# A change to a kernel

A Trainium2 kernel in Tile. Each change is traced through the code before it is run; then its result is given, and at the end why.

## The inputs

From the reference program:

~~~python
D_MODEL = 2048
BATCH = 1
SEQ = 256
DEPTH = 2
N_A_LAYERS = DEPTH // 2
N_B_LAYERS = DEPTH - N_A_LAYERS
RMS_EPS = 1e-6
ROPE_BASE = 10000.0
RET_HEADS = 8
RET_QK_DIM = D_MODEL // RET_HEADS
RET_V_DIM = 2 * D_MODEL // RET_HEADS
RET_CHUNK = 128
MLA_HEADS = D_MODEL // 128
MLA_NOPE_DIM = 128
MLA_ROPE_DIM = 64
MLA_V_DIM = 128
MLA_KV_RANK = 512
MLA_Q_RANK = 3 * MLA_KV_RANK
ATTN_BLOCK = 128
D_FF = 4 * D_MODEL
kernel_name = "yoco_retention_mla_hybrid"
_drawn_inputs = setup_inputs
def setup_inputs(seed: int = 0) -> dict:
    key = jax.random.key(seed)
    ks = jax.random.split(key, 24)
    f32 = jnp.float32
    out_gain = (2.0 * DEPTH) ** -0.5
    def w(k, shape, fan_in, gain=1.0):
        return jax.random.normal(k, shape, f32) * (gain * fan_in ** -0.5)
    def g(k, shape):
        return 1.0 + 0.02 * jax.random.normal(k, shape, f32)
    nA, nB = N_A_LAYERS, N_B_LAYERS
    ret_in_width = 2 * RET_HEADS * RET_QK_DIM + 2 * RET_HEADS * RET_V_DIM
    x = jax.random.normal(ks[0], (BATCH, SEQ, D_MODEL), f32)
    offset = jax.random.randint(ks[1], (BATCH, 1), 0, 1024, dtype=jnp.int32)
    positions = offset + jnp.arange(SEQ, dtype=jnp.int32)[None, :]
    return {
        "x": x,
        "positions": positions,
        "norm_mix": g(ks[2], (DEPTH, D_MODEL)),
        "norm_mlp": g(ks[3], (DEPTH, D_MODEL)),
        "ret_w_in": w(ks[4], (nA, D_MODEL, ret_in_width), D_MODEL),
        "ret_w_out": w(ks[5], (nA, RET_HEADS * RET_V_DIM, D_MODEL), RET_HEADS * RET_V_DIM, out_gain),
        "kv_norm_in": g(ks[6], (D_MODEL,)),
        "mla_w_kv_down": w(ks[7], (D_MODEL, MLA_KV_RANK + MLA_ROPE_DIM), D_MODEL),
        "mla_kv_norm": g(ks[8], (MLA_KV_RANK,)),
        "mla_w_kv_up": w(ks[9], (MLA_KV_RANK, MLA_HEADS * (MLA_NOPE_DIM + MLA_V_DIM)), MLA_KV_RANK),
        "mla_k_nope_norm": g(ks[10], (MLA_NOPE_DIM,)),
        "mla_k_pe_norm": g(ks[11], (MLA_ROPE_DIM,)),
        "mla_w_dq": w(ks[12], (nB, D_MODEL, MLA_Q_RANK), D_MODEL),
        "mla_q_norm": g(ks[13], (nB, MLA_Q_RANK)),
        "mla_w_uq": w(ks[14], (nB, MLA_Q_RANK, MLA_HEADS * (MLA_NOPE_DIM + MLA_ROPE_DIM)), MLA_Q_RANK),
        "mla_q_nope_norm": g(ks[15], (nB, MLA_NOPE_DIM)),
        "mla_q_pe_norm": g(ks[16], (nB, MLA_ROPE_DIM)),
        "mla_w_o": w(ks[17], (nB, MLA_HEADS * MLA_V_DIM, D_MODEL), MLA_HEADS * MLA_V_DIM, out_gain),
        "mlp_w1": w(ks[18], (DEPTH, D_MODEL, D_FF), D_MODEL),
        "mlp_w2": w(ks[19], (DEPTH, D_FF, D_MODEL), D_FF, out_gain),
    }
def setup_inputs(seed=0):
    import zlib
    import numpy as np
    out = dict(_drawn_inputs(seed))
    spreads = {}
    factors = {'norm_mix': 4.4,
     'norm_mlp': 3.551,
     'kv_norm_in': 8.0,
     'mla_kv_norm': 8.0,
     'mla_k_nope_norm': 8.0,
     'mla_k_pe_norm': 8.0,
     'mla_q_norm': 8.0,
     'mla_q_nope_norm': 8.0,
     'mla_q_pe_norm': 8.0}
    for name, (base, spread) in spreads.items():
        noise = np.random.default_rng([zlib.crc32(name.encode()), seed]).standard_normal(out[name].shape)
        drawn = base * np.exp(spread * noise) if base else spread * noise
        out[name] = jnp.asarray(drawn.astype(out[name].dtype))
    for name, factor in factors.items():
        out[name] = (out[name] * factor).astype(out[name].dtype)
    return out
~~~

## The kernel

This version passes the check below. Parts that the changes do not touch are left out, as marked.

~~~python
import itertools
import math
from contextlib import ExitStack
import numpy as np
import concourse.bass as bass
import concourse.tile as tile
from concourse import mybir
from concourse._compat import with_exitstack
F32 = mybir.dt.float32
F32R = mybir.dt.float32r
BF16 = mybir.dt.bfloat16
I32 = mybir.dt.int32
AF = mybir.ActivationFunctionType
ALU = mybir.AluOpType
AX = mybir.AxisListType
PSUM = bass.MemoryType.PSUM
class Firsts:
    def __init__(self, pairs):
        self.pairs = pairs
    def __len__(self):
        return len(self.pairs)
    def __getitem__(self, i):
        return self.pairs[i][0]
P = 128
NT = 2
S = NT * P
D = 2048
KD = D // P
NB = 4
EPS = 1e-6
RH, RDK, RDV = 8, 256, 512
NOPE, ROPE, MV, KVR, QR = 128, 64, 128, 512, 1536
KV_NBS, Q_NB = (320, 256), 384
GROUPS = (4, 4, 4, 4)
SEVEN = (3, 5, 7)
QUERY, FOUR = (3, 4, 6, 7), (3, 5, 6, 7)
PI = math.pi
G_MIX0, G_MLP0, G_KV, G_MIX1, G_MLP1 = 0, 16, 32, 48, 64
G_CKV, G_CQ, G_KN, G_QN, G_ALL = 80, 84, 96, 97, 98
C_INVR, C_INVM, C_MASK, C_ID, C_ALL = 0, 128, 160, 544, 672
MAGIC = 1.5 * 2.0**23
MAGIC_HI = 1.5 * 2.0**35
def _pi_parts():
    two_pi = 2 * PI
    c1 = round(two_pi * 2**9) / 2**9
    c2 = round((two_pi - c1) * 2**23) / 2**23
    return c1, c2, two_pi - c1 - c2
@with_exitstack
def yoco(ctx: ExitStack, tc: tile.TileContext, a):
    nc = tc.nc
    pool = ctx.enter_context(tc.tile_pool(name="sb", bufs=1))
    psum = ctx.enter_context(tc.tile_pool(name="ps", bufs=1, space=PSUM))
    def f2k(shape, name, dtype=F32):
        return pool.tile([P, *shape], dtype, tag="f2k", bufs=14, name=name)
    def small(w, name):
        return pool.tile([P, w], F32, tag="small", bufs=36, name=name)
    def shaped(t, shape):
        v = t[:, : math.prod(shape)]
        return v.rearrange("p (a b) -> p a b", a=shape[0]) if len(shape) == 2 else v
    def bank(tag, shape, name):
        t = psum.tile([P, 512], F32, tag=tag, bufs=4 if tag == "acc" else 2, name=name)
        return shaped(t, shape)
    def two_banks(name):
        return psum.tile([P, 2, 512], F32, tag="at", bufs=1, name=name)
    def act_tile(name, dtype=F32R):
        return pool.tile([P, 2, 2, S], dtype, tag="act", bufs=24, name=name)
    queue = []
    clock, count = [0], itertools.count()
    def later(n, fn):
        queue.append((clock[0] + n, next(count), fn))
    def run_first():
        i = min(range(len(queue)), key=lambda i: queue[i][:2])
        due, _, fn = queue.pop(i)
        fn()
    def tick():
        clock[0] += 1
        while queue and min(q[0] for q in queue) <= clock[0]:
            run_first()
    def need(items, n):
        while len(items) < n:
            run_first()
    gains = pool.tile([P, G_ALL], F32, name="gains")
    cst = pool.tile([P, C_ALL], F32, name="cst")
    pos_i = pool.tile([P, NT], I32, name="pos_i")
    gpe = pool.tile([P, 2 * ROPE], F32, name="gpe")
# ... lines 86 to 88 left out
    neg_half = pool.tile([P, 16], F32, name="neg_half")
# ... lines 90 to 92 left out
    dram = ctx.enter_context(tc.tile_pool(name="dr", bufs=1, space=bass.MemoryType.DRAM))
    x_home = [[dram.tile([P, 512], F32, name=f"xh_{t}_{b}") for b in range(NB)] for t in range(NT)]
    x = [[None] * NB for t in range(NT)]
    def x_tiles(name):
        def bring(b):
            both = act_tile(f"x_{name}{b}", F32)
            for t in range(NT):
                x[t][b] = both[:, t].rearrange("p i s -> p (i s)")
                nc.gpsimd.dma_start(x[t][b], x_home[t][b])
        for b in range(NB):
            later(2 * b, lambda b=b: bring(b))
    def to_home(c, p):
        for j in range(2):
            for t in range(NT):
                for part in c[t][j]:
                    nc.gpsimd.dma_start(x_home[t][2 * p + j], part, accum_op=ALU.add)
    def into_x(done, c, p):
        for j in range(2):
            later(2 * j, lambda j=j: done(2 * p + j, [c[t][j] for t in range(NT)]))
    def gain(col):
        return gains[:, col : col + 1]
    def rstd(total, n, w, name):
        m = small(w, f"{name}_m")
        nc.gpsimd.tensor_scalar(m, total, 1.0 / n, EPS, op0=ALU.mult, op1=ALU.add)
        r = small(w, f"{name}_r")
        nc.gpsimd.tensor_tensor(r, m, neg_half[:, :w], op=ALU.pow)
        return r
    def rstds(total, sizes, name):
        w = total.free_size()
        m, r = small(w, f"{name}_m"), small(w, f"{name}_r")
        view = m.rearrange("p (t i h) -> p t i h", t=NT, i=len(sizes))
        for i, n in enumerate(sizes):
            nc.vector.tensor_scalar(view[:, :, i], total[:, :, i], 1.0 / n, EPS, op0=ALU.mult, op1=ALU.add)
        nc.gpsimd.tensor_tensor(r, m, neg_half[:, :w], op=ALU.pow)
        return r.rearrange("p (t i h) -> p t i h", t=NT, i=len(sizes))
    def square_sum(src, acc, name):
        junk = pool.tile([P, 512], BF16, tag="junk", bufs=1, name=f"{name}_sq")
        nc.scalar.activation(junk[:, : src.free_size()], src, AF.Square, accum_out=acc)
    def split(h, l, src, scale=None):
        if scale is None:
            nc.scalar.copy(h, src)
            return nc.vector.tensor_tensor(l, src, h.bitcast(F32), op=ALU.subtract)
        nc.scalar.activation(h, src, AF.Copy, scale=scale)
        return nc.vector.scalar_tensor_tensor(
            l, src, scale, h.bitcast(F32), op0=ALU.mult, op1=ALU.subtract
        )
    def split_act(v, src, scales=(None, None)):
        if scales == (None, None):
            split(v[:, :, 0], v[:, :, 1], src)
        else:
            for j in range(2):
                split(v[:, j, 0], v[:, j, 1], src[:, j], scales[j])
    def transposed(srcs, name):
        tp = bank("tp", [2, S], name)
        for j in range(2):
            for t in range(NT):
                nc.tensor.transpose(tp[:, j, t * P : (t + 1) * P], srcs(t, j), ident)
        return tp
    def stream(w, chunk, cols, name, use, done=None, before=None):
        raw = pool.tile([P, 2048], F32, tag="raw", bufs=3, name=f"{name}_raw")
# ... lines 153 to 155 left out
        for half in range(2):
            wh = pool.tile([P, 1024], F32R, tag="wh", bufs=5, name=f"{name}_wh{half}")
            wl = pool.tile([P, 1024], F32R, tag="wl", bufs=5, name=f"{name}_wl{half}")
            cuts = 1
            if before is not None:
                cuts = 1 if half else 2
                m = n // cuts
                for i in range(cuts):
# ... lines 164 to 174 left out
        tick()
    def piece(w, chunk, acc, act, g, nk, nb, name, before=None, done=None):
        if before is None:
            need(act, 2 * g + 2)
        def use(half, wh, wl):
            for j in range(2):
                k = g * 4 + half * 2 + j
                rh, rl = (v[:, j * nb : (j + 1) * nb] for v in (wh, wl))
                for t in range(NT):
                    ah, al = (act[k // 2][:, j, i, t * P : (t + 1) * P] for i in range(2))
                    nc.tensor.matmul(acc[t], ah, rh, start=k == 0, stop=False)
                    nc.tensor.matmul(acc[t], ah, rl, start=False, stop=False)
                    nc.tensor.matmul(acc[t], al, rh, start=False, stop=k == nk - 1)
        stream(
            w, chunk, 4 * nb, f"{name}{g}", use, done and (lambda: done(acc)),
            before and (lambda half: before(2 * g + half)),
        )
    def gemm_t(w, chunk0, act, nk, name, done):
        acc = accs(512, name)
        n = nk // 8
        for g in range(n):
            need(act, 4 * g + 4)
            def use(half, wh, wl):
                for j in range(4):
                    k = g * 8 + half * 4 + j
                    a = act[k // 2][:, k % 2]
                    for f in range(2):
                        cols = slice(j * 256 + f * P, j * 256 + (f + 1) * P)
                        def low():
                            nc.tensor.matmul(acc[f][:, 0:S], wl[:, cols], a[:, 0], start=False, stop=False)
# ... lines 205 to 209 left out
                        if k == 0:
                            low()
            stream(w, chunk0 + g, 2048, f"{name}{g}", use, (lambda: done(acc)) if g == n - 1 else None)
    def queued_behind(ins, before):
        tc.add_manual_dep(
            ins.ins, before.ins.name,
            mybir.DependencyInfo(mybir.DependencyClass.NoSync, mybir.DependencyReason.DATA), reason="order",
        )
    def quad(w, chunk, x, mm, name):
        raw = pool.tile([P, 2048], F32, tag="raw", bufs=3, name=f"{name}_raw")
        nc.sync.dma_start(raw, w[chunk])
        v, more = x
        def a(t, k):
            return [v[:, k, i, t * P : (t + 1) * P] for i in range(2)]
        def s(n):
            return [more[:, n // 2, i, n % 2 * P : (n % 2 + 1) * P] for i in range(2)]
        def parts(src, n, part, after=None):
            wh = pool.tile([P, 1024], F32R, tag="wh", bufs=5, name=f"{name}_wh{part}")
            wl = pool.tile([P, 1024], F32R, tag="wl", bufs=5, name=f"{name}_wl{part}")
            low = split(wh[:, : n * 512], wl[:, : n * 512], src)
            if after is not None:
                queued_behind(low, after)
            return [[i[:, j * 512 : (j + 1) * 512] for i in (wh, wl)] for j in range(n)]
# ... lines 233 to 244 left out
        u = [pool.tile([P, 2, 512], F32, tag="us", bufs=2, name=f"{name}_u{i}") for i in range(2)]
# ... lines 246 to 261 left out
        mm("p7", s(0), u3)
    def gemm_pair(w, chunk0, act, kinds, name, done):
        made = {}
        total, count = {}, {}
        for seven in kinds:
            for key in ("c11", "c12", "c21"):
                total[key] = total.get(key, 0) + (1 if seven else 2)
            for key in ("p1", "p5", "p6", "p7") if seven else ("c22", "c22"):
                total[key] = total.get(key, 0) + 1
        def get(key):
            if key not in made:
                if key in ("p6", "p7"):
                    both = two_banks(f"{name}_p67")
                    made["p6"], made["p7"] = both[:, 0], both[:, 1]
                else:
                    made[key] = bank("tp" if key[0] == "p" else "acc", [512], f"{name}_{key}")
            return made[key]
        def mm(key, lhs, rhs):
            dst, n = get(key), count.get(key, 0)
            count[key] = n + 1
            (ah, al), (bh, bl) = lhs, rhs
            nc.tensor.matmul(dst, ah, bh, start=n == 0, stop=False)
            nc.tensor.matmul(dst, ah, bl, start=False, stop=False)
            nc.tensor.matmul(dst, al, bh, start=False, stop=n == total[key] - 1)
        for i in range(len(kinds)):
            need(act, i + 1)
            v, more = act[i]
            quad(w, chunk0 + i, (v, more if kinds[i] else None), mm, f"{name}{i}")
            if i == len(kinds) - 1:
                queue.append((clock[0] + 1, -1, lambda: pair_out(made, name, done)))
            tick()
# ... lines 293 to 300 left out
        def rest():
            nc.vector.tensor_tensor(v, o["p5"], v, op=ALU.subtract)
            nc.vector.tensor_tensor(o["p5"], o["p5"], u, op=ALU.subtract)
            done([[(o["c11"], o["p1"]), (o["c12"], v)], [(o["c21"], u), (o["c22"], o["p5"])]])
        later(1, rest)
    def summed(c):
        for row in c:
            for block in row:
                nc.vector.tensor_tensor(block[0], block[0], block[1], op=ALU.add)
        return [[block[0] for block in row] for row in c]
    def with_sums(blocks, name):
        blocks = blocks.rearrange("p j (t n) -> p (j t) n", t=NT)
        sums = f2k([4, P], f"{name}_sum")
        nc.vector.tensor_tensor(sums[:, 0:2], blocks[:, 0:2], blocks[:, 1:4:2], op=ALU.subtract)
        nc.vector.tensor_tensor(sums[:, 2], sums[:, 1], blocks[:, 0], op=ALU.subtract)
        nc.vector.tensor_tensor(sums[:, 3], blocks[:, 2], sums[:, 2], op=ALU.add)
        more = act_tile(f"{name}_more")
        split_act(more, sums.rearrange("p (j t) n -> p j (t n)", j=2))
        return more
    def accs(nb, name):
        return [bank("acc", [nb], f"{name}_acc{t}") for t in range(NT)]
    def gemm(w, chunk0, act, nk, nb, name, done, before=None):
        acc = accs(nb, name)
        n = nk // 4
        for g in range(n - 1):
            piece(w, chunk0 + g, acc, act, g, nk, nb, name, before)
        last_piece(w, chunk0, acc, act, nk, nb, name, done, before)
    def last_piece(w, chunk0, acc, act, nk, nb, name, done, before=None):
        g = nk // 4 - 1
        piece(w, chunk0 + g, acc, act, g, nk, nb, name, before, done)
    def gemm_blocks(w, chunk_of, w_pair, act, nk, name, done):
        n = nk // 4
        parts = Firsts(act)
        first = [accs(512, f"{name}{b}") for b in range(2)]
        for b in range(2):
            for g in range(n - 1):
                need(act, 2 * g + 2)
                piece(w, chunk_of(b) + g, first[b], parts, g, nk, 512, f"{name}{b}")
        for b in range(2):
            need(act, 2 * n)
            last_piece(w, chunk_of(b), first[b], parts, nk, 512, f"{name}{b}", lambda acc, b=b: done(b, acc))
        gemm_pair(w_pair, 0, act, [k in FOUR for k in range(8)], f"{name}p", lambda c: into_x(done, c, 1))
    def x_block_t(blocks, b, g0s, outs, name, sums):
        for k2 in range(2):
            tp = transposed(
                lambda t, j: blocks[t][:, (2 * k2 + j) * P : (2 * k2 + j + 1) * P], f"{name}_tp{b}{k2}"
            )
            for g0, out in zip(g0s, outs):
                scales = [gain(g0 + b * 4 + k2 * 2 + j) for j in range(2)]
                v = act_tile(f"{name}{g0}_{b}{k2}")
# ... lines 351 to 353 left out
                elif 2 * b + k2 in sums:
# ... lines 355 to 357 left out
                    split_act(v, u)
                    out.append((v, with_sums(u, f"{name}{b}{k2}")))
                else:
                    split_act(v, tp, scales)
                    out.append((v, None))
    def x_rstd(ss, name):
        r = []
        for t in range(NT):
            tot = small(1, f"{name}_tot{t}")
            nc.vector.reduce_sum(tot, ss[t], axis=AX.X)
            r.append(rstd(tot, D, 1, f"{name}{t}"))
        return r
    def add_to_x(acc, b, ss, name):
        for t in range(NT):
            for part in acc[t] if isinstance(acc[t], tuple) else (acc[t],):
                nc.vector.tensor_tensor(x[t][b], part, x[t][b], op=ALU.add)
            if ss is not None:
                square_sum(x[t][b], ss[t][:, b : b + 1], f"{name}_{t}{b}")
    def into_next(ss, g0s, outs, r, name, sums=()):
        def done(b, acc):
            add_to_x(acc, b, ss, name)
            blocks = [x[t][b] for t in range(NT)]
            for t in range(NT):
                nc.gpsimd.dma_start(x_home[t][b], blocks[t])
            later(1, lambda: x_block_t(blocks, b, g0s, outs, name, sums))
            if b == NB - 1:
                r.extend(x_rstd(ss, name))
        return done
    c1, c2, c3 = _pi_parts()
    pos_f = pool.tile([P, NT], F32, name="pos_f")
    def sincos(inv, w, name):
        n = NT * w
        def f2k(shape, name):
            return shaped(act_tile(name, F32).rearrange("p j i s -> p (j i s)"), shape)
# ... lines 392 to 406 left out
        def less(dst, src, kk, c):
            nc.gpsimd.tensor_scalar(part, kk, c, None, op0=ALU.mult)
            nc.gpsimd.tensor_tensor(dst, src, part, op=ALU.subtract)
# ... lines 410 to 417 left out
        lim = 3.1415925
        nc.gpsimd.tensor_scalar(r, r, lim, -lim, op0=ALU.min, op1=ALU.max)
        def finish(zero):
            sc = f2k([2, n], f"{name}_sc")
            nc.scalar.activation(sc, r, AF.Sin, bias=zero)
            return sc.rearrange("p i (t w) -> p i t w", t=NT)
        return finish
    scale = (NOPE + ROPE) ** -0.5
    rope_tab = pool.tile([P, 2, S], F32, name="rope_tab")
    pe_tabs = [[pool.tile([P, 2, ROPE], F32, name=f"petab{t}{i}") for i in range(2)] for t in range(NT)]
    gqn = pool.tile([P, 1], F32, name="gqn")
    def mla_tables():
        sm = mla_sc[0](no_turn[0])
        for t in range(NT):
            for i, s in ((0, 1.0), (1, scale)):
                tab = pe_tabs[t][i]
                g = gpe[:, i * ROPE : (i + 1) * ROPE]
                for half in range(2):
                    cols = slice(half * 32, half * 32 + 32)
                    other = slice(32 - half * 32, 64 - half * 32)
                    nc.vector.scalar_tensor_tensor(
                        tab[:, 0, cols], sm[:, 1, t], s, g[:, cols], op0=ALU.mult, op1=ALU.mult
                    )
                    nc.vector.scalar_tensor_tensor(
                        tab[:, 1, cols], sm[:, 0, t], s * (2 * half - 1), g[:, other], op0=ALU.mult, op1=ALU.mult
                    )
    def ret_tables():
        nc.vector.tensor_copy(pos_f, pos_i)
        ret_sc.append(sincos(cst[:, C_INVR : C_INVR + 128], 128, "tr"))
    def scale_tables():
        r0.extend(x_rstd(ss0, "n0"))
        zero = small(1, "no_turn")
        nc.gpsimd.tensor_scalar(zero, r0[1], 0.0, None, op0=ALU.mult)
        no_turn.append(zero)
        sc = ret_sc[0](zero)
        scaled = f2k([2, NT, P], "tr_scaled")
        for t in range(NT):
            nc.vector.tensor_scalar(scaled[:, :, t], sc[:, :, t], r0[t], None, op0=ALU.mult)
        def turn():
            nc.scalar.copy(rope_tab, transposed(lambda t, j: scaled[:, j, t], "tr_tp"))
        later(2, turn)
    act0, sums0, r0, ret_sc, mla_sc, no_turn = [], [], [], [], [], []
    def first_inputs(c):
        t = f2k([2, S], f"x0t_{c}")
        nc.sync.dma_start(t, a["xt"][:, 2 * c : 2 * c + 2, :])
        v = act_tile(f"a0_{c}")
        split_act(v, t, [gain(G_MIX0 + 2 * c + j) for j in range(2)])
        act0.append(v)
        sums0.append(None)
        if c in FOUR:
            def sum_up():
                again = f2k([2, S], f"x0s_{c}")
                nc.sync.dma_start(again, a["xt"][:, 2 * c : 2 * c + 2, :])
                for j in range(2):
                    nc.scalar.activation(again[:, j], again[:, j], AF.Copy, scale=gain(G_MIX0 + 2 * c + j))
                sums0[c] = with_sums(again, f"a0s_{c}")
            later(9 + c, sum_up)
    ss0 = [small(NB, f"ss0_{t}") for t in range(NT)]
    def x_in(t, b):
        return a["x"][t * P : (t + 1) * P, b * 512 : (b + 1) * 512]
    def load_x(b):
        for t in range(NT):
            x0 = f2k([512], f"x0_{t}{b}")
            nc.sync.dma_start(x0, x_in(t, b))
            square_sum(x0, ss0[t][:, b : b + 1], f"n0_{t}{b}")
            nc.gpsimd.dma_start(x_home[t][b], x0)
    def start(half):
        first_inputs(half)
        if half == 3:
            nc.sync.dma_start(pos_i, a["pos"])
            nc.sync.dma_start(cst, a["cst"])
            nc.sync.dma_start(gpe, a["gpe"])
        if half == 5:
            ret_tables()
        if half == 7:
            for b in range(NB):
                later(2 + b, lambda b=b: load_x(b))
            later(6, scale_tables)
            later(12, lambda: mla_sc.append(sincos(cst[:, C_INVM : C_INVM + 32], 32, "tm")))
            later(20, mla_tables)
    def ret_rope(acc, out, name, wait):
        u = f2k([2, S], f"{name}_u")
        for i in range(2):
            nc.scalar.copy(u[:, i], acc[i][:, S:])
            nc.vector.tensor_tensor(u[:, i], acc[i][:, 0:S], u[:, i], op=ALU.add)
        def rotate():
            q = f2k([2, S], f"{name}_q")
            v = f2k([2, S], f"{name}_v")
            cos = rope_tab[:, 1].unsqueeze(1).to_broadcast([P, 2, S])
            nc.vector.tensor_tensor(q, u, cos, op=ALU.mult)
            for i in range(2):
                nc.vector.tensor_tensor(v[:, i], u[:, 1 - i], rope_tab[:, 0], op=ALU.mult)
            nc.vector.tensor_tensor(q[:, 0], q[:, 0], v[:, 0], op=ALU.subtract)
            nc.vector.tensor_tensor(q[:, 1], q[:, 1], v[:, 1], op=ALU.add)
            out.append(q)
        later(wait, rotate)
    def ret_scores(h, qk, out):
        dec = f2k([S], f"dec{h}")
        nc.sync.dma_start(dec, a["decay"][h])
        def go():
            q, k = qk
            sc = bank("tp", [3 * P], f"sc{h}")
            for m in range(NT):
                dst = sc[:, m * S : m * S + S - m * P]
                for j in range(2):
                    nc.tensor.matmul(dst, k[:, j, m * P : (m + 1) * P], q[:, j, m * P : S], start=j == 0, stop=j == 1)
            st = f2k([3 * P], f"st{h}")
            nc.vector.tensor_tensor(st[:, 0:S], sc[:, 0:S], dec, op=ALU.mult)
            nc.vector.tensor_tensor(st[:, S:], sc[:, S:], dec[:, 0:P], op=ALU.mult)
            sh = f2k([3 * P], f"sh{h}", F32R)
            sl = f2k([3 * P], f"sl{h}", F32R)
            split(sh, sl, st)
            out.extend((sh, sl))
        return go
    def ret_out(h, s, v, gate, y_act):
        o = two_banks(f"o{h}")
        ys = []
        for t in range(NT):
            for m in range(t + 1):
                lo = m * S + (t - m) * P
                sh, sl = (i[:, lo : lo + P] for i in s)
                vh, vl = v[m]
                nc.tensor.matmul(o[:, t], sh, vh, start=m == 0, stop=False)
                nc.tensor.matmul(o[:, t], sh, vl, start=False, stop=False)
                nc.tensor.matmul(o[:, t], sl, vh, start=False, stop=m == t)
        for t in range(NT):
            so = small(1, f"so{h}{t}")
            square_sum(o[:, t], so, f"o{h}{t}")
            ro = rstd(so, RDV, 1, f"o{h}{t}")
            y = f2k([512], f"y{h}{t}")
            nc.vector.scalar_tensor_tensor(y, o[:, t], ro, gate[t], op0=ALU.mult, op1=ALU.mult)
            ys.append(y)
        def turn():
            for k2 in range(2):
                tp = transposed(lambda t, j: ys[t][:, (2 * k2 + j) * P : (2 * k2 + j + 1) * P], f"ytp{h}{k2}")
                yt = act_tile(f"y{h}{k2}")
                more = None
                if len(y_act) in (SEVEN if h < RH // 2 else SEVEN[1:]):
                    u = f2k([2, S], f"yu{h}{k2}")
                    nc.scalar.copy(u, tp)
                    split_act(yt, u)
                    more = with_sums(u, f"y{h}{k2}")
                else:
                    split_act(yt, tp)
                y_act.append((yt, more))
        later(2, turn)
    ss = [small(NB, f"ss1_{t}") for t in range(NT)]
    act, r = [], []
    into_n1 = into_next(ss, [G_MLP0], [act], r, "n1", SEVEN)
    halves = [[], []]
    def ret_projected(h, qk, gate, v, s):
        wait = 0 if h else 8
        def keyed(acc):
            ret_rope(acc, qk, f"rk{h}", max(wait - 4, 0))
            later(max(wait - 4, 0) + (2 if h else 1), ret_scores(h, qk, s))
        gemm_t(a["ret_w_qk"], h * 2, act0, KD, f"rq{h}", lambda acc: ret_rope(acc, qk, f"rq{h}", max(wait - 2, 0)))
        gemm_t(a["ret_w_qk"], (RH + h) * 2, act0, KD, f"rk{h}", keyed)
    def ret_valued(src, h, s, v, gate):
        for t in range(NT):
            vh = f2k([512], f"vh{h}{t}", F32R)
            vl = f2k([512], f"vl{h}{t}", F32R)
            split(vh, vl, src[t], r0[t])
            v.append((vh, vl))
        later(1, lambda: ret_out(h, s, v, gate, halves[h // 4]))
    def ret_out_half(i):
        w = a["ret_w_out"]
        if i:
            x_tiles("ro")
        for p in range(2):
            first = SEVEN[1:] if i else SEVEN
            def done(c, p=p):
                into_x(into_n1, c, p) if i else to_home(c, p)
            gemm_pair(w, p * 16 + 8 * i, halves[i], [k in first for k in range(8)], f"ro{i}{p}", done)
    for h in range(RH):
        qk, gate, v, s = [], [], [], []
        if h == 0:
            def gated(acc, gate=gate):
                src = [f2k([512], f"gate_raw{t}") for t in range(NT)]
                for t in range(NT):
                    nc.scalar.copy(src[t], acc[t])
                def silu():
                    for t in range(NT):
                        g = f2k([512], f"gate0{t}")
                        nc.scalar.activation(g, src[t], AF.Silu, scale=r0[t])
                        gate.append(g)
                later(8, silu)
            gemm(a["ret_w_gv0"], 0, act0, KD, 512, "rg0", gated, start)
            ret_projected(h, qk, gate, v, s)
            gemm(
                a["ret_w_gv0"], 4, act0, KD, 512, "rv0",
                lambda acc, v=v, s=s, gate=gate: ret_valued(acc, 0, s, v, gate),
            )
            continue
        def paired(c, h=h, gate=gate, v=v, s=s):
            c = summed(c)
            for t in range(NT):
                nc.scalar.activation(c[t][0], c[t][0], AF.Silu, scale=r0[t])
                gate.append(c[t][0])
            ret_valued([c[t][1] for t in range(NT)], h, s, v, gate)
        ret_projected(h, qk, gate, v, s)
        if h == RH // 2:
            ret_out_half(0)
        need(r0, NT)
        while None in [sums0[k] for k in FOUR]:
            run_first()
        gemm_pair(a["ret_w_gv"], (h - 1) * 8, list(zip(act0, sums0)), [k in FOUR for k in range(8)], f"rp{h}", paired)
    ret_out_half(1)
    def mlp(layer, act, r, done):
        w1, w2 = a[f"mlp_w1_{layer}"], a[f"mlp_w2_{layer}"]
        f0 = 0
        for gi, nf in enumerate(GROUPS):
            hid, blocks = [], []
            kinds = [i in FOUR for i in range(2 * nf)]
            last = gi == len(GROUPS) - 1
            def up(c, p, hid=hid, blocks=blocks):
                need(r, NT)
                c = summed(c)
                for t in range(NT):
                    for i in range(2):
                        nc.scalar.activation(c[t][i], c[t][i], AF.Relu, scale=r[t])
                def turn(i):
                    for q in (2 * i, 2 * i + 1):
                        name = f"hid{layer}_{p}{q}"
                        tp = transposed(
                            lambda t, j: c[t][q // 2][:, (q % 2 * 2 + j) * P : (q % 2 * 2 + j + 1) * P], f"{name}_tp"
                        )
                        u = f2k([2, S], f"{name}_u")
                        nc.scalar.activation(u, tp, AF.Square)
                        v = act_tile(name)
                        split_act(v, u)
                        blocks.append((v, with_sums(u, name) if len(blocks) in FOUR else None))
                        hid.append(v)
                later(0, lambda: turn(0))
                later(1, lambda: turn(1))
            for p in range(f0 // 2, (f0 + nf) // 2):
                seven = SEVEN if p else SEVEN[1:]
                gemm_pair(
                    w1, p * 8, act, [i in seven for i in range(8)], f"u{layer}_{p}", lambda c, p=p, up=up: up(c, p)
                )
            if last:
                x_tiles(f"mlp{layer}")
            for p in range(2):
                if last and p:
                    for b in (2, 3):
                        need(hid, 2 * nf)
                        gemm(
                            a[f"mlp_w2t_{layer}"], (b - 2) * nf, hid, 4 * nf, 512, f"d{layer}_{gi}{b}",
                            lambda acc, b=b: done(b, acc),
                        )
                    continue
                def add(c, p=p, last=last):
                    into_x(done, c, p) if last else to_home(c, p)
                gemm_pair(w2, p * 32 + 2 * f0, blocks, kinds, f"d{layer}_{gi}{p}", add)
            f0 += nf
    ss = [small(NB, f"ss2_{t}") for t in range(NT)]
    act_kv, act_q, r2 = [], [], []
    mlp(0, act, r, into_next(ss, [G_KV, G_MIX1], [act_kv, act_q], r2, "n2", QUERY))
    need(r2, 2)
    def pe_rope(dst, u, src, t, i, heads):
        def tab(j, lo, n):
            return pe_tabs[t][i][:, j, lo : lo + n].unsqueeze(1).to_broadcast([P, heads, n])
        nc.vector.tensor_tensor(dst, src, tab(0, 0, 64), op=ALU.mult)
        nc.vector.tensor_tensor(u[:, :, 0:32], src[:, :, 32:64], tab(1, 0, 32), op=ALU.mult)
        nc.vector.tensor_tensor(u[:, :, 32:64], src[:, :, 0:32], tab(1, 32, 32), op=ALU.mult)
        nc.vector.tensor_tensor(dst, dst, u, op=ALU.add)
    down = [[], []]
    sck = [small(2, f"sck{t}") for t in range(NT)]
    rc, ckv = [], []
    kpe_t = pool.tile([P, 2, S], F32R, name="kpe_t")
    def downed(acc, b):
        for t in range(NT):
            d = f2k([KV_NBS[b]], f"down{t}{b}")
            nc.scalar.activation(d, acc[t], AF.Copy, scale=r2[t])
            down[t].append(d)
            square_sum(d[:, 0:S], sck[t][:, b : b + 1], f"ck{t}{b}")
        if b == 0:
            return
        kps = []
        for t in range(NT):
            tot = small(1, f"cktot{t}")
            nc.vector.reduce_sum(tot, sck[t], axis=AX.X)
            rc.append(rstd(tot, KVR, 1, f"ck{t}"))
            spe = small(1, f"spe{t}")
            raw = down[t][0][:, S:]
            square_sum(raw, spe, f"kpe{t}")
            rp = rstd(spe, ROPE, 1, f"kpe{t}")
            kp = f2k([2, 2, ROPE], f"kp{t}")
            nc.vector.tensor_scalar(kp[:, 1, 1], raw, rp, None, op0=ALU.mult)
            pe_rope(kp[:, 0, 0:1], kp[:, 1, 0:1], kp[:, 1, 1:2], t, 0, 1)
            parts = f2k([2, 2, ROPE], f"kpp{t}", F32R)
            for i in range(2):
                nc.scalar.copy(parts[:, 0, i], kp[:, 0, 0])
            nc.vector.tensor_tensor(parts[:, 1, 0], kp[:, 0, 0], parts[:, 0, 0].bitcast(F32), op=ALU.subtract)
            nc.vector.memset(parts[:, 1, 1].bitcast(F32), 0.0)
            kps.append(parts.bitcast(F32))
        def turn():
            tp = transposed(lambda t, j: kps[t][:, j].rearrange("p h c -> p (h c)"), "kpe_tp")
            nc.scalar.copy(kpe_t, tp)
            for k2 in range(2):
                tp = transposed(lambda t, j: down[t][k2][:, j * P : (j + 1) * P], f"ckvtp{k2}")
                v = act_tile(f"ckv{k2}")
                split_act(v, tp, [gain(G_CKV + 2 * k2 + j) for j in range(2)])
                ckv.append(v)
        later(2, turn)
    for b in range(2):
        gemm(a[f"mla_w_kv_down_{b}"], 0, act_kv, KD, KV_NBS[b], f"kd{b}", lambda acc, b=b: downed(acc, b))
    ssq = [small(3, f"ssq{t}") for t in range(NT)]
    cq, rq = [], []
# ... lines 726 to 736 left out
        def turn():
            for k2 in range(2):
                tp = transposed(lambda t, j: cqb[t][:, (2 * k2 + j) * P : (2 * k2 + j + 1) * P], f"cqtp{b}{k2}")
                v = act_tile(f"cq{b}{k2}")
                split_act(v, tp, [gain(G_CQ + b * 4 + 2 * k2 + j) for j in range(2)])
                cq.append(v)
        later(1, turn)
    def queried_pair(c):
        c = summed(c)
        for j in range(2):
            queried([c[t][j] for t in range(NT)], j)
    gemm_pair(a["mla_w_dqp"], 0, act_q, [k in QUERY for k in range(8)], "dqp", queried_pair)
    gemm(a["mla_w_dq"], 8, [v for v, _ in act_q], KD, 512, "dq2", lambda acc: queried(acc, 2))
    k_t, v_s, vs = [], [], []
    def keyed(acc, b):
# ... lines 752 to 771 left out
        def turn():
            tp = transposed(lambda t, j: kr[t][:, 1, j], f"kntp{b}")
            kt = act_tile(f"kt{b}")
            split(kt[:, 0], kt[:, 1], tp, gain(G_KN))
            k_t.append(kt)
# ... lines 777 to 779 left out
    nc.vector.tensor_scalar(gqn, gain(G_QN), scale, None, op0=ALU.mult)
    o_act = []
    def query(acc, b):
        qr, qu = [], []
# ... lines 784 to 809 left out
        def turn():
            tp = transposed(lambda t, j: qr[t][0][:, j, 0:NOPE], f"qntp{b}")
            raw = f2k([2, S], f"qt{b}")
            nc.scalar.activation(raw, tp, AF.Copy, scale=gqn)
            qt = [f2k([2, S], f"qt{b}{i}", F32R) for i in range(2)]
            split(qt[0], qt[1], raw)
            tp = transposed(lambda t, j: qr[t][1][:, j].rearrange("p i c -> p (i c)"), f"qptp{b}")
            qpe = f2k([2, S], f"qpe{b}", F32R)
            nc.scalar.copy(qpe, tp)
            later(3, lambda: score(b, qt, qpe))
# ... lines 820 to 837 left out
            cut = mask[:, cols].unsqueeze(1).to_broadcast([P, 2, (t + 1) * P])
            nc.vector.tensor_tensor(p[t], sc[:, :, cols], cut, op=ALU.add)
        neg = small(4, f"mx{b}")
        den = small(4, f"den{b}")
        inv = small(4, f"inv{b}")
        for t in range(NT):
            nc.vector.tensor_reduce(neg[:, 2 * t : 2 * t + 2], p[t], axis=AX.X, op=ALU.max, negate=True)
        for t in range(NT):
            for hh in range(2):
                i = 2 * t + hh
                view = p[t][:, hh]
                nc.scalar.activation(view, view, AF.Exp, bias=neg[:, i : i + 1], accum_out=den[:, i : i + 1])
        nc.vector.reciprocal(inv, den)
        for t in range(NT):
            for hh in range(2):
                i = 2 * t + hh
                view = p[t][:, hh]
                nc.scalar.activation(view, view, AF.Copy, scale=inv[:, i : i + 1])
        def turn():
            pt = []
            for hh in range(2):
                tp = bank("tp", [3 * P], f"ptp{b}{hh}")
                for i, src in enumerate((p[0][:, hh], p[1][:, hh, 0:P], p[1][:, hh, P:])):
                    nc.tensor.transpose(tp[:, i * P : (i + 1) * P], src, ident)
                o = f2k([3 * P], f"pt{b}{hh}")
                nc.scalar.copy(o, tp)
                pt.append(o)
            later(2, lambda: values(b, pt))
        later(3, turn)
    def values(b, pt):
        o = bank("tp", [2, S], f"ao{b}")
        for hh in range(2):
            nc.tensor.matmul(o[:, hh], v_s[b][:, 0, hh], pt[hh][:, 0:S], start=True, stop=False)
            nc.tensor.matmul(o[:, hh, P:S], v_s[b][:, 1, hh], pt[hh][:, S:], start=False, stop=True)
        v = act_tile(f"ot{b}")
        if b in FOUR:
            u = f2k([2, S], f"ou{b}")
            nc.scalar.copy(u, o)
            split_act(v, u)
            o_act.append((v, with_sums(u, f"ot{b}")))
        else:
            split_act(v, o)
            o_act.append((v, None))
    for b in range(8):
        gemm(a["mla_w_uq"], b * 3, cq, 12, Q_NB, f"uq{b}", lambda acc, b=b: query(acc, b))
    ss = [small(NB, f"ss3_{t}") for t in range(NT)]
    act, r = [], []
    x_tiles("wo")
    gemm_blocks(
        a["mla_w_o"], lambda b: b * 4, a["mla_w_op"], o_act, KD, "wo", into_next(ss, [G_MLP1], [act], r, "n3", SEVEN)
    )
    def finish(b, acc):
        add_to_x(acc, b, None, "")
        for t in range(NT):
            nc.sync.dma_start(a["out"][t * P : (t + 1) * P, b * 512 : (b + 1) * 512], x[t][b])
    mlp(1, act, r, finish)
    while queue:
        run_first()
def _chunks(w, nb, kb=4):
    k, n = w.shape
    w = w.reshape(k // (kb * P), kb, P, n // nb, nb).transpose(3, 0, 2, 1, 4)
    return np.ascontiguousarray(w).reshape(-1, P, kb * nb)
def _quads(w):
    k, n = w.shape
    w = w.reshape(k // 256, 2, P, n // 1024, 2, 512).transpose(3, 0, 2, 1, 4, 5)
    w = np.stack([w[:, :, :, 0, 0], w[:, :, :, 1, 1], w[:, :, :, 0, 1], w[:, :, :, 1, 0]], axis=3)
    return np.ascontiguousarray(w).reshape(-1, P, 2048)
def _constants():
    f = np.float32
    inv = []
    for dim in (RDK, ROPE):
        e = np.arange(0, dim, 2, dtype=np.float64) / dim
        inv.append(f(1.0) / (10000.0**e).astype(f))
    row = np.concatenate(inv)
    cst = np.zeros((P, C_ALL), f)
    cst[:, C_INVR : C_INVR + 160] = row
    i = np.arange(P)
    causal = np.where(i[None, :] <= i[:, None], 0.0, -1e30)
    cst[:, C_MASK : C_MASK + 3 * P] = np.concatenate([causal, np.zeros((P, P)), causal], axis=1)
    cst[:, C_ID : C_ID + P] = np.eye(P)
    lg = np.log1p(-np.exp2(-5.0 - np.arange(RH, dtype=np.float64)))
    diff = np.arange(S)[None, :] - i[:, None]
    dec = np.where(diff >= 0, np.exp(np.maximum(diff, 0) * lg[:, None, None]), 0.0) * RDK**-0.5
    return cst, dec.astype(f)
def kernel(**inputs):
    import concourse.bacc as bacc
    from concourse.bass_utils import run_bass_kernel_spmd
    g = {n: np.asarray(v) for n, v in inputs.items()}
    x = g["x"][0]
    def cols(v):
        return v.reshape(-1, P).T
    mix, mlp = g["norm_mix"], g["norm_mlp"]
    gains = np.concatenate(
        [cols(v) for v in (
            mix[0], mlp[0], g["kv_norm_in"], mix[1], mlp[1], g["mla_kv_norm"], g["mla_q_norm"][0],
            g["mla_k_nope_norm"], g["mla_q_nope_norm"][0],
        )], axis=1)
    gpe = np.concatenate([g["mla_k_pe_norm"], g["mla_q_pe_norm"][0]])
    cst, dec = _constants()
    w_in = g["ret_w_in"][0]
    gv = np.stack(
        [w_in[:, -RH * RDV :].reshape(D, RH, RDV), w_in[:, 2 * RH * RDK : -RH * RDV].reshape(D, RH, RDV)], axis=2
    )
    arrays = {
        "x": x,
        "xt": x.T.reshape(KD, P, S).transpose(1, 0, 2),
        "pos": g["positions"].reshape(NT, P).T,
        "gains": gains,
        "gpe": np.broadcast_to(gpe, (P, 2 * ROPE)),
        "cst": cst,
        "decay": dec,
        "ret_w_qk": _chunks(w_in[:, : 2 * RH * RDK], RDK, 8),
        "ret_w_gv0": _chunks(gv[:, 0].reshape(D, 2 * RDV), RDV),
        "ret_w_gv": _quads(gv[:, 1:].reshape(D, (RH - 1) * 2 * RDV)),
        "ret_w_out": _quads(g["ret_w_out"][0]),
        "mla_w_kv_up": _chunks(g["mla_w_kv_up"], 512),
        "mla_w_dq": _chunks(g["mla_w_dq"][0], 512),
        "mla_w_dqp": _quads(g["mla_w_dq"][0][:, :1024]),
        "mla_w_uq": _chunks(g["mla_w_uq"][0], Q_NB),
        "mla_w_o": _chunks(g["mla_w_o"][0][:, :1024], 512),
        "mla_w_op": _quads(g["mla_w_o"][0][:, 1024:]),
    }
    down = g["mla_w_kv_down"]
    arrays["mla_w_kv_down_0"] = _chunks(np.concatenate([down[:, :256], down[:, 512:]], axis=1), KV_NBS[0])
    arrays["mla_w_kv_down_1"] = _chunks(down[:, 256:512], KV_NBS[1])
    for i in range(2):
        arrays[f"mlp_w1_{i}"] = _quads(g["mlp_w1"][i])
        arrays[f"mlp_w2_{i}"] = _quads(g["mlp_w2"][i])
        arrays[f"mlp_w2t_{i}"] = _chunks(g["mlp_w2"][i][-512 * GROUPS[-1] :, 1024:], 512)
    arrays = {n: np.ascontiguousarray(v) for n, v in arrays.items()}
    nc = bacc.Bacc("TRN2", target_bir_lowering=False, num_devices=1)
    aps = {
        n: nc.dram_tensor(f"in_{n}", v.shape, mybir.dt.from_np(v.dtype), kind="ExternalInput").ap()
        for n, v in arrays.items()
    }
    aps["out"] = nc.dram_tensor("out_0", (S, D), F32, kind="ExternalOutput").ap()
    with tile.TileContext(nc) as tc:
        yoco(tc, aps)
    r = run_bass_kernel_spmd(nc, [{f"in_{n}": v for n, v in arrays.items()}], core_ids=[0])
    return r.results[0]["out_0"].reshape(1, S, D)
~~~

## The check

Each version is built for the chip and then run in the instruction-level simulator with its race detector on. The run must end, and the outputs must be finite and agree with the reference within bounds. A version can fail by a data race, a semaphore race, a deadlock, NaN or inf, wrong values, a read of memory that it has not written, or a refusal by the build. The simulator fills memory that was never written with NaN and refuses most reads of bytes that still belong to an earlier tile. Tile gives a tile its slot at its first write; tiles of one tag take their slots in the order in which the code first writes them, while other ready work may be reordered; a deadlock over slots is found when the kernel is built. The race detector takes semaphore waits and drains, with what follows from them, as order. Queue order serves between TensorE's matmuls and transposes, except in the row-tile case below; on another engine it does not order a compute instruction's write after an earlier compute instruction's read, whatever the distance. It also counts as data races, when nothing orders them, two engines on one PSUM bank and 32-partition quadrant, reads included; two matmuls from different row tiles of one tiling mode into one bank and quadrant; and two Pool instructions in which different Q7 cores both read or both write the same 16 partitions, the cores being counted from each operand's start partition. A wait on an engine's compute instruction covers its earlier compute instructions. Most reads of SBUF or PSUM bytes last written under another tensor's name are refused, padding included.

## Change 1, to the kernel above

~~~diff
--- before.py
+++ after.py
@@ -32,7 +32,7 @@
 NOPE, ROPE, MV, KVR, QR = 128, 64, 128, 512, 1536
 KV_NBS, Q_NB = (320, 256), 384
 GROUPS = (4, 4, 4, 4)
-SEVEN = (3, 5, 7)
+SEVEN, LATE, ODD, HEAD = (3, 5, 7), (5, 7), (1, 3, 5, 7), (2, 4, 6, 7)
 QUERY, FOUR = (3, 4, 6, 7), (3, 5, 6, 7)
 PI = math.pi
 G_MIX0, G_MLP0, G_KV, G_MIX1, G_MLP1 = 0, 16, 32, 48, 64
@@ -464,7 +464,7 @@
         split_act(v, t, [gain(G_MIX0 + 2 * c + j) for j in range(2)])
         act0.append(v)
         sums0.append(None)
-        if c in FOUR:
+        if c in HEAD:
             def sum_up():
                 again = f2k([2, S], f"x0s_{c}")
                 nc.sync.dma_start(again, a["xt"][:, 2 * c : 2 * c + 2, :])
@@ -552,7 +552,7 @@
                 tp = transposed(lambda t, j: ys[t][:, (2 * k2 + j) * P : (2 * k2 + j + 1) * P], f"ytp{h}{k2}")
                 yt = act_tile(f"y{h}{k2}")
                 more = None
-                if len(y_act) in (SEVEN if h < RH // 2 else SEVEN[1:]):
+                if len(y_act) in (HEAD if h < RH // 2 else LATE):
                     u = f2k([2, S], f"yu{h}{k2}")
                     nc.scalar.copy(u, tp)
                     split_act(yt, u)
@@ -563,7 +563,7 @@
         later(2, turn)
     ss = [small(NB, f"ss1_{t}") for t in range(NT)]
     act, r = [], []
-    into_n1 = into_next(ss, [G_MLP0], [act], r, "n1", SEVEN)
+    into_n1 = into_next(ss, [G_MLP0], [act], r, "n1", ODD)
     halves = [[], []]
     def ret_projected(h, qk, gate, v, s):
         wait = 0 if h else 8
@@ -584,7 +584,7 @@
         if i:
             x_tiles("ro")
         for p in range(2):
-            first = SEVEN[1:] if i else SEVEN
+            first = LATE if i else HEAD
             def done(c, p=p):
                 into_x(into_n1, c, p) if i else to_home(c, p)
             gemm_pair(w, p * 16 + 8 * i, halves[i], [k in first for k in range(8)], f"ro{i}{p}", done)
@@ -618,16 +618,15 @@
         if h == RH // 2:
             ret_out_half(0)
         need(r0, NT)
-        while None in [sums0[k] for k in FOUR]:
+        while None in [sums0[k] for k in HEAD]:
             run_first()
-        gemm_pair(a["ret_w_gv"], (h - 1) * 8, list(zip(act0, sums0)), [k in FOUR for k in range(8)], f"rp{h}", paired)
+        gemm_pair(a["ret_w_gv"], (h - 1) * 8, list(zip(act0, sums0)), [k in HEAD for k in range(8)], f"rp{h}", paired)
     ret_out_half(1)
     def mlp(layer, act, r, done):
         w1, w2 = a[f"mlp_w1_{layer}"], a[f"mlp_w2_{layer}"]
         f0 = 0
         for gi, nf in enumerate(GROUPS):
             hid, blocks = [], []
-            kinds = [i in FOUR for i in range(2 * nf)]
             last = gi == len(GROUPS) - 1
             def up(c, p, hid=hid, blocks=blocks):
                 need(r, NT)
@@ -645,19 +644,19 @@
                         nc.scalar.activation(u, tp, AF.Square)
                         v = act_tile(name)
                         split_act(v, u)
-                        blocks.append((v, with_sums(u, name) if len(blocks) in FOUR else None))
+                        blocks.append((v, with_sums(u, name) if len(blocks) in ODD else None))
                         hid.append(v)
                 later(0, lambda: turn(0))
                 later(1, lambda: turn(1))
             for p in range(f0 // 2, (f0 + nf) // 2):
-                seven = SEVEN if p else SEVEN[1:]
+                seven = SEVEN if p % 2 else ODD if p else LATE
                 gemm_pair(
                     w1, p * 8, act, [i in seven for i in range(8)], f"u{layer}_{p}", lambda c, p=p, up=up: up(c, p)
                 )
             if last:
                 x_tiles(f"mlp{layer}")
             for p in range(2):
-                if last and p:
+                if last and p and layer:
                     for b in (2, 3):
                         need(hid, 2 * nf)
                         gemm(
@@ -667,6 +666,7 @@
                     continue
                 def add(c, p=p, last=last):
                     into_x(done, c, p) if last else to_home(c, p)
+                kinds = [i in ((LATE if last else ODD) if p else SEVEN) for i in range(2 * nf)]
                 gemm_pair(w2, p * 32 + 2 * f0, blocks, kinds, f"d{layer}_{gi}{p}", add)
             f0 += nf
     ss = [small(NB, f"ss2_{t}") for t in range(NT)]
@@ -884,7 +884,7 @@
     act, r = [], []
     x_tiles("wo")
     gemm_blocks(
-        a["mla_w_o"], lambda b: b * 4, a["mla_w_op"], o_act, KD, "wo", into_next(ss, [G_MLP1], [act], r, "n3", SEVEN)
+        a["mla_w_o"], lambda b: b * 4, a["mla_w_op"], o_act, KD, "wo", into_next(ss, [G_MLP1], [act], r, "n3", ODD)
     )
     def finish(b, acc):
         add_to_x(acc, b, None, "")
@@ -963,7 +963,7 @@
     for i in range(2):
         arrays[f"mlp_w1_{i}"] = _quads(g["mlp_w1"][i])
         arrays[f"mlp_w2_{i}"] = _quads(g["mlp_w2"][i])
-        arrays[f"mlp_w2t_{i}"] = _chunks(g["mlp_w2"][i][-512 * GROUPS[-1] :, 1024:], 512)
+    arrays["mlp_w2t_1"] = _chunks(g["mlp_w2"][1][-512 * GROUPS[-1] :, 1024:], 512)
     arrays = {n: np.ascontiguousarray(v) for n, v in arrays.items()}
     nc = bacc.Bacc("TRN2", target_bir_lowering=False, num_devices=1)
     aps = {
~~~

### Trace

1. The hunks, in order.
- Constants: adds `LATE` (5,7), `ODD` (1,3,5,7), `HEAD` (2,4,6,7).
- `first_inputs`: `sums0[c]` is made for `HEAD`, not `FOUR`; tags f2k, act.
- `ret_out.turn`: `more` for `HEAD` (h<4) or `LATE`; tags f2k, act.
- `into_n1`: sums for `ODD`; one more act tile.
- `ret_out_half`: kinds from `HEAD` or `LATE`; PSUM tags acc, tp, at.
- Head loop: drain condition and kinds of `rp{h}` use `HEAD`.
- `mlp`: `blocks` sums for `ODD`; up kinds vary with p; layer 0's last p=1 goes through `gemm_pair`; down kinds per p.
- `n3`: sums for `ODD`.
- Host: only `mlp_w2t_1` is passed.

2. The deciding lines of `quad`, `pair_out` and part of `x_block_t` are left out; they are not guessed at. The printed `gemm_pair` reads `more if kinds[i] else None`, and counts `total` from `kinds` alone.

3. Does any seven-kind index meet `more=None` while `total` counts it as seven?
- `rp{h}`: kinds `HEAD`, `sums0` made for `HEAD`, and `while None in [sums0[k] for k in HEAD]` runs before `list(zip(act0, sums0))`.
- `ro0p`: `HEAD` on both sides. `ro1p`: `LATE` on both sides, equal to the old `SEVEN[1:]`.
- Up: `LATE`, `SEVEN`, `ODD` all lie inside `ODD`, made by `x_block_t` for `2 * b + k2 in sums`.
- Down: `SEVEN`, `ODD`, `LATE` against `blocks` sums for `ODD`.
- `dqp` keeps `QUERY`; `wo` keeps `FOUR` with `values`.
Every consumer set is contained in its producer set, so the accumulation counts match.

4. Is an accumulation key left without a matmul? With `ODD` or `HEAD`: c11, c12, c21 total 4+8=12, c22 total 8, p-keys 4. With `SEVEN`: 13, 10, 3. With `LATE`: 14, 12, 2. Each list has both kinds, so `start=n == 0` and `stop` fall on real matmuls for all keys.

5. Is the new chunk range in bounds and right? Layer 0, gi=3, f0=12, p=1: `p * 32 + 2 * f0` = 56, chunks 56 to 63. `_quads` of an 8192×2048 matrix gives 2×32 = 64 chunks, column pair first. Chunks 56–63 are rows 6144–8191, columns 1024–2047, the same slice that `mlp_w2t` held. `into_x(done, c, 1)` calls `done(2)` and `done(3)`, and `add_to_x` takes tuples through `isinstance(acc[t], tuple)`. `mlp_w2t_{layer}` is read only under `last and p and layer`, so only `mlp_w2t_1` is named.

6. Is `x[t][2..3]` brought in first? `x_tiles` precedes the p loop, with `bring(b)` due at +2b ≤ +6, and sixteen ticks pass before the p=1 `pair_out`. The tiles exist when read.

7. Does the later `r2` break order? `need(r2, 2)` drains the queue: `pair_out`, `rest`, `done(2)`, `x_block_t(2)`, `done(3)`. Then `kd0` starts, and `piece` calls `need(act, 2 * g + 2)`, which pulls `x_block_t(3)`. All reads of the acc-tag banks of `d0_31` are traced before the first `kd0` matmul, so its two acc banks come free.

8. PSUM slots across pairs: does an early seven quad need a slot that still-untraced code holds? `pair_out` is queued at `clock+1` and runs in the tick of the last quad, at T. `rest` runs at T+1, after next quad 0 is traced. `later(0, turn(0))` runs in the same tick; `turn(1)` at T+2, after quad 1. The "tp" tag has 2 slots, and a seven quad takes p1 and p5 there until the pair's end.
Up p=2, 4, 6 use `ODD`, so quad 1 is seven. Up p=2 follows down `d_01` of the previous group (p is even at the group start: f0//2 = 2, 4, 6), whose `done` is `to_home`, with no tp use. The question moves to step 9.

9. What follows an up pair? Up p odd (`SEVEN`, first seven at 3) follows up p even: `turn(1)` is traced after quad 1, before quad 3. Down p=0 (`SEVEN`) follows up p odd: `need(act, i + 1)` and the same ticks place both turns before quad 3. Down p=1 with `ODD` follows down p=0 with `to_home`, traced at T+1, after quad 0 and before quad 1. So the old p1 and p5 have all readers traced before the new p1 and p5 are first written. The old p6/p7 are read in `pair_out` at T or `rest`. No cycle appears here.

10. `to_home` issues `nc.gpsimd.dma_start(x_home, part, accum_op=ALU.add)`; the Trainium skill page "PSUM — Partial Sum Buffer" states that DMA cannot reach PSUM, so `o[...]` are SBUF copies made in the hidden `pair_out` lines. Banks therefore free at T, earlier than step 9 needed.

11. Last-group down p=1 in layer 0 (`LATE`, first seven at quad 5) follows `into_x` of p=0: `done(0)` at T+1, its transposes at T+2, `done(1)` at T+3, transposes at T+4, after quad 3. Quad 5 comes later. Up p=0 (`LATE`) follows `ro11`: transposes end at T+4 likewise.

12. Retention with `HEAD`, first seven at quad 2. Before `rp{h}`: `rk{h}` ends at T; its `done` timing sits in hidden `stream` lines. If it fires at T, rotate is at T and scores (`bank("tp")`) at T+2, after quad 1 and before quad 2. If it fires at T+1, scores fall after quad 2, while p1 and p5 may hold both slots; that would be a cycle. Correction: `sc` is then written after p1/p5 and before nothing else in tp until the pair ends, so a wait suffices. The same holds for `ro00` at h=4. `ret_out` of h-1 (tag at, then tp at +2) falls in the ticks of the four `gemm_t` streams, before quad 0 of the next pair.

13. `ro01` (`HEAD`) follows `ro00` with `to_home`; `rp4` follows `ro01`. No tp user is pending there.

14. Slot pressure on act (bufs=24). At h=4: act0 8 + sums0 4 + halves[0] 8 + 4 = 24, up from 23. Head 3's last turn lands during `rk4`; head 4's y tiles come after `ro01` frees twelve. It fits with no spare. In `mlp`: act 8+4, blocks 8+4 = 24, up from 23. In the last group `x_tiles` adds four, due at ticks +0 to +6 of down p=0; act tiles are released after up p=7, whose matmuls are traced earlier. Next-group `blocks` are first written after up p even, when old blocks are freed by down p=1.

15. Peak at the end of layer 0: during `d0_31` blocks stay live, 8 v plus `more` 5 and 7 (1 is never read again after creation in p=0/`LATE`; 3 ends with p=0) = 10, x 4, and `x_block_t(0)`, `(1)` make 8 v plus sums for index 3 (1 or 2, hidden lines): 23 or 24. Earlier blocks free as quads pass, so the old total of at most 8+4+10 rises by two and stays within 24.

16. Weighing: indices, counts and sets agree; Tile orders the accesses. The open risk is a build deadlock on the act tag, exactly full at step 14 and step 15, or on tp at quad 2. The riskiest new access is p1/p5 at quad 1 under `ODD` in the up pairs, closed by `seven = SEVEN if p % 2 else ODD if p else LATE` placing it only after `to_home`. The forecast is a pass.

Verdict before the run: it passes the check (chance of passing: 66 in 100).

### Result

The version passed the check. It also gave the right result on a Trainium2 chip.

## Why change 1 passed

A near version deadlocked:

~~~text
DeadlockException: Deadlock detected!
Tile n1_tp10_6421 (needed by I-6422, InstMatmult from kernel.py::149) is waiting for a slot of tag 'tp' of pool 'ps' (bufs=2); all of that tag's slots are held by ro11_p1_6385, ro11_p5_6414.
Tile u0_0_c11_6639 (needed by I-6640, InstMatmult from kernel.py::283) is waiting for a slot of tag 'acc' of pool 'ps' (bufs=4); all of that tag's slots are held by ro11_c11_6232, ro11_c12_6240, ro11_c21_6236, ro11_c22_6244.
[cut]
~~~

From that version to this one:

~~~diff
--- before.py
+++ after.py
@@ -33,5 +33,5 @@
 KV_NBS, Q_NB = (320, 256), 384
 GROUPS = (4, 4, 4, 4)
-SEVEN, LATE, ODD, HEAD = (3, 5, 7), (5, 7), (3, 5, 6, 7), (3, 5, 6, 7)
+SEVEN, LATE, ODD, HEAD = (3, 5, 7), (5, 7), (1, 3, 5, 7), (2, 4, 6, 7)
 QUERY, FOUR = (3, 4, 6, 7), (3, 5, 6, 7)
 PI = math.pi
@@ -553,5 +553,5 @@
                 yt = act_tile(f"y{h}{k2}")
                 more = None
-                if len(y_act) in (HEAD if h < RH // 2 else ODD):
+                if len(y_act) in (HEAD if h < RH // 2 else LATE):
                     u = f2k([2, S], f"yu{h}{k2}")
                     nc.scalar.copy(u, tp)
@@ -585,5 +585,5 @@
             x_tiles("ro")
         for p in range(2):
-            first = (ODD if p else LATE) if i else HEAD
+            first = LATE if i else HEAD
             def done(c, p=p):
                 into_x(into_n1, c, p) if i else to_home(c, p)
@@ -667,5 +667,5 @@
                 def add(c, p=p, last=last):
                     into_x(done, c, p) if last else to_home(c, p)
-                kinds = [i in (ODD if p else SEVEN) for i in range(2 * nf)]
+                kinds = [i in ((LATE if last else ODD) if p else SEVEN) for i in range(2 * nf)]
                 gemm_pair(w2, p * 32 + 2 * f0, blocks, kinds, f"d{layer}_{gi}{p}", add)
             f0 += nf
~~~

The tight place is the PSUM tag "tp", `bufs=2`. A pair takes both slots, as p1 and p5, at its first quad with a true `kinds[i]`, and holds them until its output step. Transposes still queued from the previous pair use the same tag.

`into_x` runs from `rest` at T+1, T being the tick of `pair_out`. It queues `done(1)` at T+3 and `x_block_t` for block 1 at T+4, the tick after quad 3 of the next pair.

The near version had `first = (ODD if p else LATE) if i else HEAD` with `ODD` = (3, 5, 6, 7). Quad 3 of `ro11` then wrote p1 and p5 before the block 1 transposes. The message shows it: `n1_tp10_6421` waits for tp, held by `ro11_p1_6385` and `ro11_p5_6414`. Those are freed only by the output step of `ro11`, traced after quad 7. The cut message and the printed lines do not show which wait keeps that step behind the stalled transpose. `u0_0_c11_6639` waiting for acc follows from that.

The rule comes from the code and the message: no transpose into tp may be traced inside a pair after its first seven quad if the pair's output step is kept behind that transpose. `first = LATE if i else HEAD` moves that quad to 5. `(LATE if last else ODD) if p else SEVEN` does the same for `d0_31`; a failure there without it was not run.

The trace in hindsight. Step 11 decided it: `LATE` starts at quad 5, the transposes end at T+4. It applied this to `d0_31` and `u0_0`, never to `ro11` after `ro10`, where the near version stalled.

Step 12's correction is false: "a wait suffices". A tp write traced after p1 and p5 in mid-pair is the pattern that deadlocked with `n1_tp10_6421`; the pass settles that `sc` does not stall so.

Step 15 leaves index 1 out of "sums for index 3": `2 * b + k2` runs 0 to 3, and no index but 3 lies in `QUERY`, so that holds. The pass settles the act-tag doubts of steps 14 and 15.

Step 7 is wrong in two details that do no harm. `pair_out` has already run in the last `tick()` of `gemm_pair`, as step 8 says, so `need(r2, 2)` starts with `rest`. `x_block_t` for block 3 is run by the `tick()` that ends the first `kd0` stream, since `need(act, 2 * g + 2)` asks for only two items there.

Steps 9, 10, 12 and 15 rested on left-out lines.

To carry over. When a change moves the first quad at which an accumulation takes all slots of a PSUM tag, count the tick of every deferred tile of that tag left by the previous pair, and check that each is traced before that quad. Do it for every pair, not only after an `into_x`: `ro10` follows `rp7`, whose `ytp7` transposes also come at T+4, and its `LATE` keeps it safe.
